# A change to a kernel

A Trainium2 kernel in Tile for eight cores. Each change is traced through the code before it is run; then its result is given, and at the end why.

## The inputs

From the reference program:

~~~python
D_MODEL = 1024
BATCH = 1
SEQ = 512
DEPTH = 1
D_RNN = D_MODEL
RNN_BLOCKS = 8
RNN_BLOCK_W = D_RNN // RNN_BLOCKS
CONV_RNN = 4
RG_LRU_C = 8.0
DIFF_HEADS = 4
DIFF_HEAD_DIM = 64
DIFF_QK = DIFF_HEADS * 2 * DIFF_HEAD_DIM
DIFF_WIDTH = DIFF_HEADS * 2 * DIFF_HEAD_DIM
FOX_HEADS = 8
FOX_HEAD_DIM = 64
FOX_WIDTH = FOX_HEADS * FOX_HEAD_DIM
N_BUCKETS = 32
MAX_EXACT = N_BUCKETS // 2
MAX_DISTANCE = 128
Q_BLOCK = 128
D_FF = ((8 * D_MODEL // 3 + 127) // 128) * 128
CONV_FFN = 3
N_BRANCH = 3
EPS = 1e-6
IN_WIDTHS = (D_RNN, D_RNN, DIFF_QK, DIFF_QK, DIFF_WIDTH, FOX_WIDTH, FOX_WIDTH, FOX_WIDTH, FOX_HEADS, N_BRANCH * D_MODEL)
N_IN = int(sum(IN_WIDTHS))
IN_SPLITS = tuple(int(v) for v in np.cumsum(IN_WIDTHS)[:-1])
kernel_name = "hybrid_rglru_diffattn_fox_gated_trunk"
~~~

The reference program's inputs, by name, type and shape, before any split over the cores:

~~~text
x: bfloat16 [1, 512, 1024]
norm1_g: bfloat16 [1, 1024]
w_in: bfloat16 [1, 1024, 8200]
rnn_conv_w: bfloat16 [1, 4, 1024]
rnn_conv_b: bfloat16 [1, 1024]
rg_w_r: bfloat16 [1, 8, 128, 128]
rg_b_r: bfloat16 [1, 1024]
rg_w_i: bfloat16 [1, 8, 128, 128]
rg_b_i: bfloat16 [1, 1024]
rg_a: bfloat16 [1, 1024]
diff_lq1: bfloat16 [1, 64]
diff_lk1: bfloat16 [1, 64]
diff_lq2: bfloat16 [1, 64]
diff_lk2: bfloat16 [1, 64]
diff_subln_g: bfloat16 [1, 128]
rel_bias: bfloat16 [32, 4]
fox_b_f: bfloat16 [1, 8]
gate_b: bfloat16 [1, 3, 1024]
w_br_rnn: bfloat16 [1, 1024, 1024]
w_br_diff: bfloat16 [1, 512, 1024]
w_br_fox: bfloat16 [1, 512, 1024]
w_out: bfloat16 [1, 1024, 1024]
norm2_g: bfloat16 [1, 1024]
ffn_up: bfloat16 [1, 1024, 5632]
ffn_conv_w: bfloat16 [1, 3, 5632]
ffn_conv_b: bfloat16 [1, 5632]
ffn_down: bfloat16 [1, 2816, 1024]
final_g: bfloat16 [1024]
~~~

## The kernel

This version passes the check below. Parts that the changes do not touch are left out, as marked.

~~~python
import math
import numpy as np
import ml_dtypes
import concourse.bass as bass
import concourse.tile as tile
from concourse import mybir
BF = mybir.dt.bfloat16
F32 = mybir.dt.float32
HF = mybir.dt.float16
A = mybir.AluOpType
AF = mybir.ActivationFunctionType
AX = mybir.AxisListType
C8 = ("core_a", "core_b", "hbm")
NEG = -1.0e30
LNEXP = "natural_log_exp_and_others"
TANHEXP = "exp_and_others"
def input_shard_spec():
    return {
        "rnn_conv_w": (None, None, C8),
        "rnn_conv_b": (None, C8),
        "rg_w_r": (None, C8, None, None),
        "rg_b_r": (None, C8),
# ... lines 23 to 36 left out
def _bucket(n):
    if n < 16:
        return n
    v = 16 + int(np.float32(np.log(np.float32(n) / np.float32(16.0))) / np.float32(math.log(8.0)) * np.float32(16.0))
    return min(v, 31)
def _consts():
    i = np.arange(128)
    ident = (i[:, None] == i[None, :]).astype(np.float32)
    anti = (i[:, None] + i[None, :] == 127).astype(np.float32)
    mask = np.where(i[None, :] > i[:, None], NEG, 0.0).astype(np.float32)
    tri = (i[:, None] <= i[None, :]).astype(np.float32)
    pack = np.concatenate([ident, anti, mask, tri], axis=1).astype(ml_dtypes.bfloat16)
    oh = np.zeros((33, 768), np.float32)
    for y in range(767):
# ... lines 51 to 56 left out
def kernel(tc, ins, outs):
    nc = tc.nc
    out = outs[0]
    ins = {k: v[tuple(slice(None) for _ in v.shape)] for k, v in ins.items()}
    pack, oh = _consts()
    pack_d = nc.inline_tensor(pack, name="cpack")
    oh_d = nc.inline_tensor(oh, name="coh")
    u_d = nc.dram_tensor("u_scratch", [1, 768], BF)
    NH = 2
    W = 512 // NH
    TH = 4 // NH
    LAM0 = 0.8 - 0.6 * math.exp(0.0)
    ROWS = [(0, 128), (128, 128), (256, 96)]
    with tc.sbuf_pool(name="const", bufs=1) as cp, tc.sbuf_pool(name="wts", bufs=1) as wp, \
# ... lines 71 to 73 left out
        x_t = [ap_.tile([128, 1024], BF, name=f"x_t{t}", tag=f"row{t}") for t in range(4)]
        xs = ins["x"][0].rearrange("(t p) c -> p t c", p=128)
        cpk = cp.tile([128, 4, 128], BF, name="cpk")
        mhalf = cp.tile([128, 8], F32, name="mhalf")
        nc.vector.memset(mhalf[:], -0.5)
        for t in (0, 1, 3):
            nc.sync.dma_start(out=x_t[t][:], in_=xs[:, t, :])
        nc.scalar.dma_start(out=cpk[:], in_=pack_d[:, :].rearrange("p (a b) -> p a b", a=4))
        nc.scalar.dma_start(out=x_t[2][:], in_=xs[:, 2, :])
        nc.scalar.preload_act_table_set(LNEXP)
        relc = cp.tile([33, 1], BF, name="relc")
        nc.vector.memset(relc[32:33, :], NEG)
        nc.sync.dma_start(out=relc[0:32, :], in_=ins["rel_bias"])
        oh_sb = cp.tile([33, 768], BF, name="oh_sb")
        nc.sync.dma_start(out=oh_sb[:], in_=oh_d[:, :])
        NP = 12
        prow = cp.tile([NP, 128], BF, name="prow")
        g1row = cp.tile([8, 128], BF, name="g1row")
        nc.gpsimd.dma_start(out=g1row[:], in_=ins["norm1_g"][0].rearrange("(a b) -> a b", b=128))
        nc.gpsimd.dma_start(out=prow[0:1, :], in_=ins["rg_a"])
        nc.gpsimd.dma_start(out=prow[1:5, :], in_=ins["rnn_conv_w"][0])
        nc.gpsimd.dma_start(out=prow[5:6, :], in_=ins["rnn_conv_b"])
        nc.gpsimd.dma_start(out=prow[6:7, :], in_=ins["rg_b_r"])
        nc.gpsimd.dma_start(out=prow[7:8, :], in_=ins["rg_b_i"])
        nc.gpsimd.dma_start(out=prow[8:11, :], in_=ins["gate_b"][0])
        nc.gpsimd.dma_start(out=prow[11:12, :], in_=ins["diff_subln_g"])
        pid = nc.partition_id()
        BUFS = {"mm": 2, "s": 2, "t": 2, "o": 2}
        def psum(tag, shape=(128, 512), dt=F32):
            return pp.tile(list(shape), dt, name=tag, tag=tag, bufs=BUFS[tag])
        def mm_ps(shape=(128, 512)):
            return psum("mm", shape)
        yr_all = [rp.tile([128, 8, 256], HF, name=f"yr_all{c}") for c in range(2)]
        yd_all = [rp.tile([128, 8, 128], HF, name=f"yd_all{c}") for c in range(2)]
        yf_all = [rp.tile([64, 8, 256], HF, name=f"yf_all{c}") for c in range(2)]
        m_all = [rp.tile([128, 8, W], BF, name=f"m_all{c}") for c in range(NH)]
        x1_all = [rp.tile([128, 8, W], BF, name=f"x1_all{c}") for c in range(NH)]
        ss_all = [rp.tile([128, 8, TH], F32, name=f"ss_all{c}") for c in range(NH)]
        h_all = [[rp.tile([ROWS[j][1], 8, W], BF, name=f"h_all{c}_{j}") for j in range(3)] for c in range(NH)]
        x2_all = [rp.tile([128, 8, 128], BF, name=f"x2_all{t}") for t in range(4)]
        ss3_all = [rp.tile([128, 8, 1], F32, name=f"ss3_all{t}") for t in range(4)]
        shared = [*yr_all, *yd_all, *yf_all, *m_all, *x1_all, *ss_all, *[t for l in h_all for t in l], *x2_all, *ss3_all]
        with tc.collective(replica_groups=[list(range(8))], shared_outs=[t[:] for t in shared], sems=NH * 9 + 8) as cc:
            sem_i = [0]
            def ag(dst, src, pat="R p f -> S p R f"):
                k = sem_i[0]
                sem_i[0] += 1
                inc = cc.remote_dma_broadcast_einops(dst, src, remote_sem=cc.sems[k], repeat=pat)
                cc.wait_inc(cc.sems[k], inc, acquire=[dst])
            ident, anti, maskn, tri = (cpk[:, i, :] for i in range(4))
            w_in = ins["w_in"][0]
            def wslice(dst, src, off, n):
                nc.sync.dma_start(out=dst, in_=src[:, bass.ds(off, n)].rearrange("(k p) c -> p k c", p=128))
            def wtile(name, n=128, tag=None):
                return wp.tile([128, 8, n], BF, name=name, tag=tag or name)
            ident16 = cp.tile([128, 128], HF, name="ident16")
            onesb = cp.tile([128, 128], BF, name="onesb")
            nc.vector.memset(onesb[:], 1.0)
            wz = ap_.tile([128, 512], BF, name="wz", tag="kT")
            nc.vector.memset(wz[:], 0.0)
            ccol = ap_.tile([128, 4, 128], HF, name="ccol")
            nc.vector.memset(ccol[:], 0.0)
            qz = [ap_.tile([128, 256], HF, name=f"qz{c}") for c in range(2)]
            for c in range(2):
                nc.vector.memset(qz[c][:], 0.0)
            xp = ap_.tile([128, 515], HF, name="xp")
            nc.vector.memset(xp[:, 0:3], 0.0)
            qaug = ap_.tile([128, 512], HF, name="qaug")
            kaug = ap_.tile([128, 512], HF, name="kaug")
            nc.vector.memset(qaug[:], 0.0)
            for i in range(3):
                wps = psum("o", (128, 512))
                nc.tensor.matmul(wps[:], lhsT=onesb[:], rhs=wz[:], start=True, stop=True)
            ss = ap_.tile([128, 4], F32, name="ss")
            rstd = ap_.tile([128, 4], F32, name="rstd")
            diag = ap_.tile([128, 4, 128], HF, name="diag")
            hT = [ap_.tile([128, 2, 512], HF, name=f"hT{i}", tag=f"hT{i}") for i in range(4)]
            rb = ap_.tile([128, 512], HF, name="rb")
            ssb = ap_.tile([128, 4], F32, name="ssb")
            junk = [ap_.tile([128, 1024], BF, name="junk", tag=f"a{k}") for k in ("v", "2")]
            def stat(t):
                nc.scalar.activation(junk[0][:, 0:512], x_t[t][:, 0:512], AF.Square, scale=1.0 / 32, accum_out=ss[:, t:t + 1])
                nc.vector.scalar_tensor_tensor(junk[1][:, 0:512], x_t[t][:, 512:1024], 1.0 / 1024, x_t[t][:, 512:1024], A.mult, A.mult, accum_out=ssb[:, t:t + 1])
            def rstd1(h):
                h2 = slice(2 * h, 2 * h + 2)
                nc.vector.scalar_tensor_tensor(ss[:, h2], ss[:, h2], 1e-6, ssb[:, h2], A.add, A.add)
                nc.gpsimd.tensor_tensor(rstd[:, h2], ss[:, h2], mhalf[:, 0:2], A.pow)
            def mkdiag(t):
                nc.vector.tensor_scalar(diag[:, t, :], ident, rstd[:, t:t + 1], None, A.mult)
            def raw_t(t, pss):
                for kp in range(4):
                    for k2 in range(2):
                        kd = kp * 2 + k2
                        nc.tensor.transpose(pss[kp][:, k2, (t % 2) * 128:(t % 2 + 1) * 128], x_t[t][:, kd * 128:(kd + 1) * 128], ident)
            def raw_evac(hh_, pss, kps):
                for kp in kps:
                    dst = hT[kp][:, :, hh_ * 256:(hh_ + 1) * 256]
                    if kp % 2 == 0:
                        nc.vector.tensor_tensor(dst, pss[kp][:], g1[:, 2 * kp:2 * kp + 2].unsqueeze(2).to_broadcast([128, 2, 256]), A.mult)
                    else:
                        for k2 in range(2):
                            kd = 2 * kp + k2
                            nc.scalar.activation(dst[:, k2, :], pss[kp][:, k2, :], AF.Copy, scale=g1[:, kd:kd + 1])
            g1 = cp.tile([128, 8], F32, name="g1")
            stat(0)
            stat(1)
            rstd1(0)
            h0 = [psum(tag, (128, 2, 256), BF) for tag in ("mm", "s", "mm", "s")]
            raw_t(0, h0)
            gps = psum("t", (128, 8), BF)
            nc.tensor.transpose(gps[:], g1row[:], ident[0:8, 0:8])
            nc.vector.tensor_copy(g1[:], gps[:])
            raw_t(1, h0)
            raw_evac(0, h0, range(4))
            h1 = [psum(tag, (128, 2, 256), BF) for tag in ("t", "t", "o", "o")]
            raw_t(2, h1)
            raw_t(3, h1)
            stat(2)
            raw_evac(1, h1, range(4))
            stat(3)
            u_sb = cp.tile([1, 768], BF, name="u_sb")
            for lo, n in ((0, 512), (512, 256)):
                ups_ = psum("s", (1, n))
                nc.tensor.matmul(ups_[:], lhsT=relc[:], rhs=oh_sb[:, lo:lo + n], start=True, stop=True)
                nc.scalar.activation(u_sb[:, lo:lo + n], ups_[:], AF.Copy)
            def ls_a(e, zz):
                nc.vector.scalar_tensor_tensor(e, zz, -1.0, zz, A.mult, A.min)
                nc.scalar.activation(e, e, AF.Exp)
            def ls_b(e):
                nc.scalar.activation(e, e, AF.Ln, bias=1.0)
            def ls_c(dst, e, zz):
                nc.vector.scalar_tensor_tensor(dst, zz, 0.0, e, A.min, A.subtract)
            pps = psum("t", (128, NP), BF)
            nc.tensor.transpose(pps[:], prow[:], ident[0:NP, 0:NP])
            pc = cp.tile([128, NP], F32, name="pc")
# ... lines 209 to 215 left out
            lnh = cp.tile([128, 1], F32, name="lnh")
            nc.gpsimd.memset(lnh[:], math.log(0.5))
            cdiag = cp.tile([128, 4, 128], HF, name="cdiag")
            for j in range(4):
                nc.vector.tensor_scalar(cdiag[:, j, :], ident, cw[:, j:j + 1], None, A.mult)
            z = ap_.tile([128, 4], F32, name="z")
            lsa = cp.tile([128, 1], F32, name="lsa")
            lse1 = cp.tile([128, 1], F32, name="lse1")
# ... lines 224 to 227 left out
            pch = cp.tile([128, 5], F32, name="pch")
            nc.vector.tensor_scalar(pch[:], pc[:, 6:11], 0.5, None, A.mult)
            sgl = cp.tile([128, 1], F32, name="sgl")
            nc.vector.tensor_scalar(sgl[:], pc[:, 11:12], 1.0 - LAM0, None, A.mult)
            ls_c(lsa[:], lse1[:], pc[:, 0:1])
            sp4 = cp.tile([128, 2], F32, name="sp4")
            nc.vector.tensor_scalar(sp4[:, 0:1], lsa[:], 4.0, None, A.mult)
            nc.vector.tensor_scalar(sp4[:, 1:2], lsa[:], 8.0, None, A.mult)
            w_xr, w_v, w_dk, w_dq, w_fqk, w_gr = wtile("w_xr"), wtile("w_v", 193), wtile("w_dk"), wtile("w_dq"), wtile("w_fqk"), wtile("w_gr")
            w_g = wp.tile([128, 8, 3, 128], BF, name="w_g")
            wslice(w_xr[:], w_in, pid * 128, 128)
            wslice(w_v[:, :, 192:193], w_in, pid + 5120, 1)
            wslice(w_v[:, :, 0:128], w_in, (pid // 2) * 128 + 3072, 128)
            wslice(w_v[:, :, 128:192], w_in, pid * 64 + 4608, 64)
            bf_c = cp.tile([128, 1], BF, name="bf_c")
            nc.sync.dma_start(out=bf_c[:], in_=ins["fox_b_f"].to_broadcast([128, 1]))
            wslice(w_dk[:], w_in, (pid // 2) * 128 + 2560, 128)
            wr = wp.tile([128, 2, 128], BF, name="wr")
            nc.sync.dma_start(out=wr[:, 0, :], in_=ins["rg_w_r"][0, 0])
            nc.sync.dma_start(out=wr[:, 1, :], in_=ins["rg_w_i"][0, 0])
            wslice(w_dq[:], w_in, (pid // 2) * 128 + 2048, 128)
            nc.sync.dma_start(out=u_d[:, :], in_=u_sb[:])
            fprow = cp.tile([4, 2, 352], BF, name="fprow")
            nc.sync.dma_start(out=fprow[0:3], in_=ins["ffn_conv_w"][0].rearrange("j (g c) -> j g c", g=2)[:, :, bass.ds(pid * 352, 352)])
            nc.sync.dma_start(out=fprow[3:4], in_=ins["ffn_conv_b"].rearrange("j (g c) -> j g c", g=2)[:, :, bass.ds(pid * 352, 352)])
            prow2 = cp.tile([2, 128], BF, name="prow2")
            nc.sync.dma_start(out=prow2[0:1, :], in_=ins["norm2_g"])
            nc.sync.dma_start(out=prow2[1:2, :], in_=ins["final_g"].unsqueeze(0))
            wslice(w_fqk[:, :, 0:64], w_in, pid * 64 + 3584, 64)
            wslice(w_fqk[:, :, 64:128], w_in, pid * 64 + 4096, 64)
            hank = cp.tile([128, 512], BF, name="hank")
            hsrc = u_d[0, bass.ds(128 - (pid % 2) * 128, 640)]
            nc.sync.dma_start(out=hank[:], in_=bass.AP(hsrc.tensor, hsrc.offset, [[1, 128], [1, 512]]))
            wslice(w_gr[:], w_in, pid * 128 + 1024, 128)
            for b in range(3):
                wslice(w_g[:, :, b, :], w_in, pid * 128 + (5128 + 1024 * b), 128)
            lqk = cp.tile([128, 4, 64], BF, name="lqk")
            for i, n in enumerate(("diff_lq1", "diff_lk1", "diff_lq2", "diff_lk2")):
                nc.gpsimd.dma_start(out=lqk[:, i, :], in_=ins[n].to_broadcast([128, 64]))
            nc.gpsimd.memset(qaug[64:65, :], -1.0)
            nc.gpsimd.memset(qaug[96:97, :], -1.0)
            ups = [ap_.tile([128, 2, 514], HF, name=f"up{j}") for j in range(3)]
            for u in ups:
                nc.gpsimd.memset(u[:, :, 0:2], 0.0)
            def proj(w, ps, ks=range(8), rhs=None):
                for kd in ks:
                    nc.tensor.matmul(ps, lhsT=w[:, kd, :], rhs=(hn(kd) if rhs is None else rhs(kd)), start=(kd == 0), stop=(kd == 7))
            hN = [ap_.tile([128, 2, 512], HF, name=f"hN{i}", tag=f"row{i}") for i in range(4)]
            def norm_h(i):
                nc.vector.tensor_tensor(hN[i][:], hT[i][:], rb[:].unsqueeze(1).to_broadcast([128, 2, 512]), A.mult)
            def hn(kd, sl=slice(None)):
                return hN[kd // 2][:, kd % 2, sl]
            vv = ap_.tile([128, 4, 192], HF, name="vv")
            def vproj(t, tag):
                ps = psum(tag, (128, 193))
                for kd in range(8):
                    nc.tensor.matmul(ps[:], lhsT=hT[kd // 2][:, kd % 2, t * 128:(t + 1) * 128], rhs=w_v[:, kd, :], start=(kd == 0), stop=(kd == 7))
                return ps
            def v_evac(t, ps):
                nc.scalar.activation(vv[:, t, :], ps[:, 0:192], AF.Copy, scale=rstd[:, t:t + 1])
            def z_evac(t, ps):
                nc.vector.scalar_tensor_tensor(z[:, t:t + 1], ps[:, 192:193], rstd[:, t:t + 1], bf_c[:, 0:1], A.mult, A.add)
            fpc = cp.tile([128, 6, 4], F32, name="fpc")
            fdiag = ap_.tile([128, 3, 3, 128], HF, name="fdiag")
            pc2 = cp.tile([128, 2], F32, name="pc2")
            g2c, fgc = pc2[:, 0:1], pc2[:, 1:2]
            gd = cp.tile([128, 128], BF, name="gd")
# ... lines 295 to 309 left out
            def prep_fg():
                nc.gpsimd.tensor_scalar(gd[:], ident, fgc, None, A.mult)
# ... lines 312 to 314 left out
            v_evac(0, v0)
            rps_ = psum("o")
            for t in range(4):
                nc.tensor.matmul(rps_[:, t * 128:(t + 1) * 128], lhsT=onesb[:], rhs=diag[:, t, :], start=True, stop=True)
            nc.vector.tensor_copy(rb[:], rps_[:])
            nc.vector.tensor_tensor(xp[:, 3:515], xr_ps[:], rb[:], A.mult)
# ... lines 321 to 332 left out
            xcb = ap_.tile([128, 512], HF, name="xcb")
            nc.scalar.activation(xcb[:], ps[:], AF.Identity, bias=cb)
            norm_h(1)
            v3 = vproj(3, "t")
            z_evac(3, v3)
            lsg = ap_.tile([128, 4], F32, name="lsg")
            lse4 = ap_.tile([128, 4], F32, name="lse4")
            nc.vector.scalar_tensor_tensor(lse4[:], z[:], -1.0, z[:], A.mult, A.min)
            norm_h(2)
            tri_t = []
            for i in range(2):
                ps = psum("o")
                nc.tensor.matmul(ps[:], lhsT=wr[:, i, :], rhs=xcb[:], start=True, stop=True)
                tt = ap_.tile([128, 512], F32, name=f"tgate{i}", tag=f"tgate{i}")
                nc.scalar.activation(tt[:], ps[:], AF.Tanh, scale=0.5, bias=pch[:, i:i + 1])
                tri_t.append(tt)
            tr, ti = tri_t
# ... lines 350 to 353 left out
            av = ap_.tile([128, 512], F32, name="av", tag="av")
            a2 = ap_.tile([128, 512], F32, name="a2", tag="a2")
            nc.scalar.activation(lse4[:], lse4[:], AF.Exp)
            nc.scalar.activation(lse4[:], lse4[:], AF.Ln, bias=1.0)
            nc.scalar.activation(a2[:], tr[:], AF.Exp, scale=sp4[:, 1:2], bias=sp4[:, 1:2])
            norm_h(3)
            kT = ap_.tile([128, 512], HF, name="kT", tag="kT")
            ps = mm_ps()
            proj(w_dk, ps[:], rhs=lambda kd: hT[kd // 2][:, kd % 2, :])
            nc.vector.tensor_tensor(kT[:], ps[:], rb[:], A.mult)
            ls_c(lsg[:], lse4[:], z[:])
            lsh = ap_.tile([128, 2, 4], HF, name="lsh")
            nc.vector.tensor_copy(lsh[:, 0, :], lsg[:])
            nc.vector.tensor_tensor(lsh[:, 1, :], lsg[:], lsh[:, 0, :], A.subtract)
            ps = mm_ps((128, 256))
            half_pe = pid % 2
            proj(w_dq, ps[:], rhs=lambda kd: hn(kd).rearrange("p (a b i) -> p a b i", a=2, b=2)[:, :, bass.ds(half_pe, 1), :].rearrange("p a b i -> p a (b i)"))
            nc.vector.tensor_scalar(qz[1][64:128, :], ps[64:128, :], 0.125, None, A.mult)
            nc.vector.tensor_scalar(qz[0][0:64, :], ps[0:64, :], 0.125, None, A.mult)
            cps = psum("t", (128, 4))
            for v in range(2):
                nc.tensor.matmul(cps[:], lhsT=tri, rhs=lsh[:, v, :], start=(v == 0), stop=False)
                for t in range(3):
                    nc.tensor.matmul(cps[:, t + 1:4], lhsT=onesb[:], rhs=lsh[:, v, t:t + 1].to_broadcast([128, 3 - t]), start=False, stop=(v == 1 and t == 2))
            nc.vector.tensor_scalar(a2[:], a2[:], 1.0 - 2.0 ** -24, None, A.min)
            nc.vector.tensor_copy(ccol[:, :, 64:65], cps[:].unsqueeze(2))
            nc.vector.tensor_tensor(ccol[:, :, 96:97], cps[:].unsqueeze(2), ccol[:, :, 64:65], A.subtract)
            def unit_s(L, score):
                s = psum("s", (128, L))
                score(s)
                nm = tp.tile([128, 1], F32, name="nm", bufs=4)
                nc.vector.tensor_reduce(nm[:], s[:], AX.X, A.max, negate=True)
                p = tp.tile([128, 512], HF, name="p", bufs=4)
                l = tp.tile([128, 1], F32, name="l", bufs=4)
                nc.scalar.activation(p[:, 0:L], s[:], AF.Exp, bias=nm[:], accum_out=l[:])
                return p, l
            def unit_r(u):
                rl = tp.tile([128, 1], F32, name="rl", bufs=4)
                nc.vector.reciprocal(rl[:], u[1][:])
                return u[0], rl
            def unit_t(L, p, rhs, dt, act):
                pt_ps = psum("t", (128, L), dt)
                for b in range(L // 128):
                    if dt == HF:
                        nc.tensor.transpose(pt_ps[:, b * 128:(b + 1) * 128], p[:, b * 128:(b + 1) * 128], rhs)
                    else:
                        nc.tensor.matmul(pt_ps[:, b * 128:(b + 1) * 128], lhsT=p[:, b * 128:(b + 1) * 128], rhs=rhs, start=True, stop=True)
                pt = tp.tile([128, 512], HF, name="pt", bufs=3)
                if act:
                    nc.scalar.activation(pt[:, 0:L], pt_ps[:], AF.Copy)
                else:
                    nc.vector.tensor_copy(pt[:, 0:L], pt_ps[:])
                return pt
            def d_s(a, c):
                L = 256 if a == 0 else 512
                off = 256 if a == 0 else 0
                def score(s):
                    nc.tensor.matmul(s[:], lhsT=qz[c][:, a * 128:(a + 1) * 128], rhs=kT[:, 0:L], start=True, stop=False)
                    nc.tensor.matmul(s[:], lhsT=anti, rhs=hank[:, off:off + L], start=False, stop=True)
                return unit_s(L, score)
            def d_t(a, u):
                return unit_t(256 if a == 0 else 512, u[0], ident16, HF, False)
            def pv(o, pt, vcols, nb, swap=False):
                for b in range(nb):
                    x_, y_ = pt[:, b * 128:(b + 1) * 128], vv[:, b, vcols]
                    nc.tensor.matmul(o, lhsT=y_ if swap else x_, rhs=x_ if swap else y_, start=(b == 0), stop=(b == nb - 1))
            yd = [ap_.tile([128, 128], HF, name=f"yd{c}") for c in range(2)]
            def d_pv1(a, u, pt):
                o = psum("o", (128, 128))
                pv(o[:], pt, slice(0, 128), 2 + 2 * a)
                rc = tp.tile([128, 1], F32, name="rc")
                nc.vector.tensor_tensor(rc[:], u[1][:], lam[:], A.mult)
                o1 = tp.tile([128, 128], F32, name="o1")
                nc.vector.tensor_scalar(o1[:], o[:], rc[:], None, A.mult)
                return o1
            def d_pv0(a, u, pt, o1):
                o = psum("o", (128, 128))
                pv(o[:], pt, slice(0, 128), 2 + 2 * a)
                od = tp.tile([128, 128], F32, name="od")
                nc.vector.scalar_tensor_tensor(od[:], o[:], u[1][:], o1[:], A.mult, A.subtract)
                return od
            def d_sq(od):
                sso = tp.tile([128, 1], F32, name="sso")
                oj = tp.tile([128, 128], F32, name="oj")
                nc.scalar.activation(oj[:], od[:], AF.Square, scale=1.0 / math.sqrt(128.0), accum_out=sso[:])
                return sso
            def d_rs(sso):
                nc.vector.tensor_scalar(sso[:], sso[:], 1e-6, None, A.add)
                rso = tp.tile([128, 1], F32, name="rso")
                nc.gpsimd.tensor_tensor(rso[:], sso[:], mhalf[:, 0:1], A.pow)
                return rso
            def d_on(od, rso):
                on = tp.tile([128, 128], HF, name="on")
                nc.vector.tensor_scalar(on[:], od[:], rso[:], None, A.mult)
                return on
            def d_out(a, on):
                tps = psum("t", (128, 128), HF)
                nc.tensor.transpose(tps[:], on[:], ident16)
                nc.vector.tensor_scalar(yd[a][:], tps[:], sgl[:], None, A.mult)
                ag(yd_all[a][:], yd[a][:])
            yf = [ap_.tile([64, 256], HF, name=f"yf{c}") for c in range(2)]
            def f_s(i):
                L = 128 * (i + 1)
                def score(s):
                    nc.tensor.matmul(s[:], lhsT=qaug[:, i * 128:(i + 1) * 128], rhs=kaug[:, 0:L], start=True, stop=False)
                    nc.tensor.matmul(s[:, L - 128:L], lhsT=ident, rhs=maskn, start=False, stop=True)
                return unit_s(L, score)
            def f_r(u):
                p, rl = unit_r(u)
                dg = tp.tile([128, 128], HF, name="dgf", bufs=2)
                nc.vector.tensor_scalar(dg[:], ident, rl[:], None, A.mult)
                return p, dg
            def f_t(i, u):
                return unit_t(128 * (i + 1), u[0], u[1][:], F32, True)
            def f_pv(i, pt):
                o = psum("o", (64, 128))
                pv(o[:], pt, slice(128, 192), i + 1, swap=True)
                nc.vector.tensor_copy(yf[i // 2][:, (i % 2) * 128:(i % 2 + 1) * 128], o[:])
                if i % 2 == 1:
                    ag(yf_all[i // 2][:], yf[i // 2][:])
            tg = [ap_.tile([128, 512], HF, name=f"tg{b}") for b in range(3)]
            def gate(b, c):
                cs = slice(c * W, (c + 1) * W)
                ps = mm_ps((128, W))
                proj(w_g[:, :, b, :], ps[:], rhs=lambda kd: hn(kd, cs))
                nc.scalar.activation(tg[b][:, cs], ps[:], AF.Tanh, scale=0.5, bias=pch[:, 2 + b:3 + b])
            hr = ap_.tile([128, 512], F32, name="hr")
            gx = ap_.tile([128, 512], F32, name="gx", tag="hT0")
            gs = ap_.tile([128, 512], F32, name="gs", tag="hT1")
            def rnn_proj(c):
                cs = slice(c * W, (c + 1) * W)
                ps = mm_ps((128, W))
                proj(w_gr, ps[:], rhs=lambda kd: hn(kd, cs))
                nc.scalar.activation(gx[:, cs], ps[:], AF.Copy)
            def rnn_sq(c):
                cs = slice(c * W, (c + 1) * W)
                nc.scalar.activation(gs[:, cs], gx[:, cs], AF.Square, scale=math.sqrt(0.044715))
            def rnn_g1(c):
                cs = slice(c * W, (c + 1) * W)
                nc.vector.scalar_tensor_tensor(gs[:, cs], gs[:, cs], 1.0, gx[:, cs], A.add, A.mult)
            def rnn_tanh(c):
                cs = slice(c * W, (c + 1) * W)
                nc.scalar.activation(gs[:, cs], gs[:, cs], AF.Tanh, scale=math.sqrt(2.0 / math.pi))
                if c == 1:
                    nc.gpsimd.tensor_scalar(gs[:, cs], gs[:, cs], 1.0, None, A.add)
                    nc.gpsimd.tensor_tensor(gs[:, cs], gs[:, cs], gx[:, cs], A.mult)
            def rnn_g2(c):
                cs = slice(c * W, (c + 1) * W)
                nc.vector.scalar_tensor_tensor(gs[:, cs], gs[:, cs], 1.0, gx[:, cs], A.add, A.mult)
            def rnn_scan(c):
                cs = slice(c * W, (c + 1) * W)
                nc.vector.tensor_tensor_scan(hr[:, cs], av[:, cs], ix[:, cs], 0.0 if c == 0 else hr[:, c * W - 1:c * W], A.mult, A.add)
            def rnn_out(c):
                cs = slice(c * W, (c + 1) * W)
                yr = ap_.tile([128, W], HF, name=f"yr{c}")
                nc.vector.scalar_tensor_tensor(yr[:], gs[:, cs], 0.5, hr[:, cs], A.mult, A.mult)
                ag(yr_all[c][:], yr[:])
            w_brd = wp.tile([128, 4, 128], BF, name="w_brd")
            nc.sync.dma_start(out=w_brd[:], in_=ins["w_br_diff"][0].rearrange("(k p) c -> p k c", p=128))
            w_brr = wtile("w_brr", tag="w_xr")
            nc.sync.dma_start(out=w_brr[:], in_=ins["w_br_rnn"][0].rearrange("(k p) c -> p k c", p=128))
            w_brf = wp.tile([64, 8, 128], BF, name="w_brf")
            nc.sync.dma_start(out=w_brf[:], in_=ins["w_br_fox"][0].rearrange("(k p) c -> p k c", p=64))
            w_o = wtile("w_o", tag="w_dk")
            nc.sync.dma_start(out=w_o[:], in_=ins["w_out"][0].rearrange("(k p) c -> p k c", p=128))
            xo_sb = ap_.tile([128, 4, 128], BF, name="xo_sb")
            nc.sync.dma_start(out=xo_sb[:], in_=ins["x"][0][:, bass.ds(pid * 128, 128)].rearrange("(t p) c -> p t c", p=128))
            w_up = wp.tile([128, 8, 2, 352], BF, name="w_up")
            wslice(w_up[:, :, 0, :], ins["ffn_up"][0], pid * 352, 352)
            def load_up1():
                nc.gpsimd.dma_start(out=w_up[:, :, 1, :], in_=ins["ffn_up"][0][:, bass.ds(pid * 352 + 2816, 352)].rearrange("(k p) c -> p k c", p=128))
            w_dn = wp.tile([128, 8, 3, 128], BF, name="w_dn")
            dn = ins["ffn_down"][0].rearrange("(r q) c -> q r c", q=352)
            def load_dn(j):
                o_, n = ROWS[j]
                nc.gpsimd.dma_start(out=w_dn[0:n, :, j, :], in_=dn[o_:o_ + n])
            xoT = ap_.tile([128, 512], BF, name="xoT")
            fgb = cp.tile([128, 128], F32, name="fgb")
            xog = ap_.tile([128, 512], F32, name="xog", tag="hT2")
            g2h = cp.tile([128, 1], F32, name="g2h")
            def prep_xo():
                tps = psum("t", (128, 512), BF)
                for t in range(4):
                    nc.tensor.transpose(tps[:, t * 128:(t + 1) * 128], xo_sb[:, t, :], ident)
                nc.vector.tensor_copy(xoT[:], tps[:])
                nc.vector.tensor_scalar(xog[:], xoT[:], g2c, None, A.mult)
                nc.vector.tensor_scalar(g2h[:], g2c, 0.5, None, A.mult)
            def prep_fgb():
                gps = psum("s", (128, 128))
                nc.tensor.matmul(gps[:], lhsT=onesb[:], rhs=gd[:], start=True, stop=True)
                nc.vector.tensor_copy(fgb[:], gps[:])
            ydv = [y[:].rearrange("p (h b) i -> p h b i", b=2) for y in yd_all]
            bm = {}
            def branches_a(c):
                cs = slice(c * W, (c + 1) * W)
                m0 = ap_.tile([128, W], HF, name=f"m0_{c}")
                m1 = ap_.tile([128, W], HF, name=f"m1_{c}")
                def diff():
                    ps0 = mm_ps((128, W))
                    for h in range(4):
                        nc.tensor.matmul(ps0[:], lhsT=w_brd[:, h, :], rhs=ydv[c][:, h], start=(h == 0), stop=(h == 3))
                    nc.vector.scalar_tensor_tensor(m0[:], tg[1][:, cs], 1.0, ps0[:], A.add, A.mult)
                def rnn():
                    ps1 = mm_ps((128, W))
                    for r in range(8):
                        nc.tensor.matmul(ps1[:], lhsT=w_brr[:, r, :], rhs=yr_all[c][:, r, :], start=(r == 0), stop=(r == 7))
                    nc.vector.scalar_tensor_tensor(m1[:], tg[0][:, cs], 1.0, ps1[:], A.add, A.mult)
                for f in ((diff, rnn) if c == 0 else (rnn, diff)):
                    f()
                nc.vector.tensor_tensor(m0[:], m0[:], m1[:], A.add)
                bm[c] = (m0, m1)
            def branches_b(c):
                cs = slice(c * W, (c + 1) * W)
                m0, m1 = bm[c]
                ps2 = mm_ps((128, W))
                for r in range(8):
                    nc.tensor.matmul(ps2[:], lhsT=w_brf[:, r, :], rhs=yf_all[c][:, r, :], start=(r == 0), stop=(r == 7))
                nc.vector.scalar_tensor_tensor(m1[:], tg[2][:, cs], 1.0, ps2[:], A.add, A.mult)
                mb = ap_.tile([128, W], BF, name=f"mb{c}")
                nc.vector.tensor_tensor(mb[:], m0[:], m1[:], A.add)
                ag(m_all[c][:], mb[:])
            x1n = ap_.tile([128, 4, 128], F32, name="x1n", tag="tgate0")
            x1_ = [None] * NH
            def x1_send(c):
# ... lines 578 to 581 left out
                x1b = ap_.tile([128, W], BF, name=f"x1b{c}")
                nc.vector.scalar_tensor_tensor(x1b[:], ps[:], g2h[:], xog[:, cs], A.mult, A.add)
                ag(x1_all[c][:], x1b[:])
                x1 = ap_.tile([128, W], F32, name=f"x1_{c}", tag=f"mw0_{c}")
                nc.vector.scalar_tensor_tensor(x1[:], ps[:], 0.5, xoT[:, cs], A.mult, A.add)
                x1s = ap_.tile([128, W], HF, name=f"x1s{c}")
# ... lines 588 to 590 left out
            def ss_send(c, x1s):
                sps = psum("o", (128, TH))
                for t in range(TH):
                    nc.tensor.matmul(sps[:, t:t + 1], lhsT=x1s[:, t * 128:(t + 1) * 128], rhs=onesb[:, 0:1], start=True, stop=True)
                ssp = ap_.tile([128, TH], F32, name=f"ssp{c}")
                nc.scalar.activation(ssp[:], sps[:], AF.Copy)
                ag(ss_all[c][:], ssp[:])
            x1h_ = [None] * NH
            def x1_half(c):
                x1h_[c] = ap_.tile([128, W], HF, name=f"x1h{c}")
                nc.gpsimd.tensor_copy(x1h_[c][:], x1_[c][:])
            def x1_nat(c):
                x1h = x1h_[c]
                tps = psum("t", (128, W), HF)
                for t in range(TH):
                    nc.tensor.transpose(tps[:, t * 128:(t + 1) * 128], x1h[:, t * 128:(t + 1) * 128], ident16)
                nc.scalar.activation(x1n[:, c * TH:(c + 1) * TH, :].rearrange("p t c -> p (t c)"), tps[:], AF.Copy)
            rsb = [None] * NH
            dgs = [None] * NH
            def rstd2_a(c):
                ss2 = ap_.tile([128, TH], F32, name=f"ss2_{c}")
                nc.vector.tensor_reduce(ss2[:], ss_all[c][:].rearrange("p r t -> p t r"), AX.X, A.add)
                nc.vector.tensor_scalar(ss2[:], ss2[:], 1.0 / 1024, 1e-6, A.mult, A.add)
                rs2 = ap_.tile([128, TH], F32, name=f"rs2_{c}")
                nc.gpsimd.tensor_tensor(rs2[:], ss2[:], mhalf[:, 0:TH], A.pow)
                dgs[c] = []
                for t in range(TH):
                    dg = tp.tile([128, 128], HF, name="dg", bufs=4)
                    nc.vector.tensor_scalar(dg[:], ident, rs2[:, t:t + 1], None, A.mult)
                    dgs[c].append(dg)
            def rstd2_b(c):
                rps = psum("o", (128, W))
                for t in range(TH):
                    nc.tensor.matmul(rps[:, t * 128:(t + 1) * 128], lhsT=onesb[:], rhs=dgs[c][t][:], start=True, stop=True)
                r_ = ap_.tile([128, W], F32, name=f"rsb{c}", tag=f"mw1_{c}")
                nc.scalar.activation(r_[:], rps[:], AF.Copy)
                rsb[c] = r_
            def up_mm(c, j, gs_=(0, 1), ps=None):
                o_, n = ROWS[j]
                ps = ps if ps is not None else mm_ps((128, 2, W))
                for g in gs_:
                    for kd in range(8):
                        nc.tensor.matmul(ps[0:n, g, :], lhsT=w_up[:, kd, g, o_:o_ + n], rhs=x1_all[c][:, kd, :], start=(kd == 0), stop=(kd == 7))
                return ps
            def up_evac(c, j, ps):
                n, b = ROWS[j][1], c * W
                nc.vector.tensor_tensor(ups[j][0:n, :, 2 + b:2 + b + W], ps[0:n], rsb[c][0:n, :].unsqueeze(1).to_broadcast([n, 2, W]), A.mult)
            def taps(c, j):
                n, b = ROWS[j][1], c * W
                u, k = ups[j], 3 + j
                uv = tp.tile([128, W], HF, name="uv", bufs=3)
                nc.scalar.activation(uv[0:n, :], u[0:n, 1, 2 + b:2 + b + W], AF.Identity, scale=fpc[0:n, k, 2:3], bias=fpc[0:n, k, 3:4])
                nc.vector.scalar_tensor_tensor(uv[0:n, :], u[0:n, 1, 1 + b:1 + b + W], fpc[0:n, k, 1:2], uv[0:n, :], A.mult, A.add)
                nc.vector.scalar_tensor_tensor(uv[0:n, :], u[0:n, 1, b:b + W], fpc[0:n, k, 0:1], uv[0:n, :], A.mult, A.add)
                return uv
            def conv(c, j):
                n, b = ROWS[j][1], c * W
                u = ups[j]
                cps_ = psum("s", (128, W))
                for i in range(3):
                    nc.tensor.matmul(cps_[0:n, :], lhsT=fdiag[0:n, j, i, 0:n], rhs=u[0:n, 0, b + i:b + i + W], start=(i == 0), stop=(i == 2))
                ug = tp.tile([128, W], HF, name="ug", bufs=3)
                nc.scalar.activation(ug[0:n, :], cps_[0:n, :], AF.Gelu_apprx_tanh, bias=fpc[0:n, j, 3:4])
                return ug
            def hsend(c, j, ug, uv):
                n = ROWS[j][1]
                hh = ap_.tile([n, W], BF, name=f"hh{c}{j}")
                nc.vector.tensor_tensor(hh[:], ug[0:n, :], uv[0:n, :], A.mult)
                ag(h_all[c][j][:], hh[:])
            dps = [[None] * TH for _ in range(NH)]
            def down(c, j, ts=None):
                for t in (range(TH) if ts is None else ts):
                    if j == 0:
                        dps[c][t] = psum("to"[c], (128, 128))
                    for r in range(8):
                        nc.tensor.matmul(dps[c][t][:], lhsT=h_all[c][j][:, r, t * 128:(t + 1) * 128], rhs=w_dn[0:ROWS[j][1], r, j, :],
                                         start=(j == 0 and r == 0), stop=(j == 2 and r == 7))
            def x2_send(c, t):
                g = c * TH + t
                x2 = ap_.tile([128, 128], F32, name=f"x2_{g}", tag=f"x2_{g}")
                nc.vector.tensor_tensor(x2[:], dps[c][t][:], x1n[:, g, :], A.add)
                x2b = ap_.tile([128, 128], BF, name=f"x2b{g}")
                ss3 = ap_.tile([128, 1], F32, name=f"ss3_{g}")
                j2 = tp.tile([128, 128], F32, name="j2", tag="oj")
                nc.vector.tensor_tensor(x2b[:], x2[:], fgb[:], A.mult)
                nc.scalar.activation(j2[:], x2[:], AF.Square, scale=1.0 / 32, accum_out=ss3[:])
                ag(ss3_all[g][:], ss3[:])
                ag(x2_all[g][:], x2b[:])
            sd4_ = [None] * 4
            def final_s(g):
                j3 = tp.tile([128, 8], F32, name="j3")
                ss4 = ap_.tile([128, 1], F32, name=f"ss4_{g}")
                nc.scalar.activation(j3[:], ss3_all[g][:, :, 0], AF.Identity, bias=eps8[:], accum_out=ss4[:])
                sd4_[g] = ap_.tile([128, 1], F32, name=f"sd4_{g}")
                nc.scalar.activation(sd4_[g][:], ss4[:], AF.Sqrt)
            def final(g, act=False):
                rs4 = ap_.tile([128, 1], F32, name=f"rs4_{g}")
                nc.vector.reciprocal(rs4[:], sd4_[g][:])
                of_ = ap_.tile([128, 8, 128], BF, name=f"of{g}", tag=f"row{g}")
                if act:
                    nc.scalar.activation(of_[:], x2_all[g][:], AF.Copy, scale=rs4[:])
                else:
                    nc.vector.tensor_scalar(of_[:], x2_all[g][:], rs4[:], None, A.mult)
                nc.sync.dma_start(out=out[0, g * 128:(g + 1) * 128, :], in_=of_[:].rearrange("p r c -> p (r c)"))
            lprod = cp.tile([128, 2, 64], F32, name="lprod")
            nc.vector.tensor_tensor(lprod[:], lqk[:, 0:4:2, :], lqk[:, 1:4:2, :], A.mult)
            lsum = cp.tile([128, 2], F32, name="lsum")
            nc.vector.tensor_reduce(lsum[:], lprod[:], AX.X, A.add)
            nc.scalar.activation(a2[:], a2[:], AF.Ln, scale=-1.0, bias=1.0)
            rnn_proj(0)
            uA1 = d_s(0, 1)
            nc.scalar.activation(a2[:], a2[:], AF.Exp, scale=0.5, bias=lnh[:])
            uA0 = d_s(0, 0)
            cck = psum("o")
            for t in range(4):
                nc.tensor.matmul(cck[:, t * 128:(t + 1) * 128], lhsT=ccol[:, t, :], rhs=ident16, start=True, stop=True)
            nc.scalar.activation(kaug[64:128, :], cck[64:128, :], AF.Copy)
            lexp = cp.tile([128, 2], F32, name="lexp")
            nc.scalar.activation(lexp[:], lsum[:], AF.Exp)
            rnn_sq(0)
            fq_ps = mm_ps()
            proj(w_fqk, fq_ps[:])
            nc.scalar.activation(kaug[0:64, :], fq_ps[64:128, :], AF.Copy)
            nc.scalar.preload_act_table_set(TANHEXP)
            ix = ap_.tile([128, 512], F32, name="ix")
            nc.vector.scalar_tensor_tensor(ix[:], ti[:], 1.0, xcb[:], A.add, A.mult)
            uA1 = unit_r(uA1)
            uA0 = unit_r(uA0)
            nc.vector.tensor_scalar(qaug[0:64, :], fq_ps[0:64, :], 0.125, None, A.mult)
            lam = cp.tile([128, 1], F32, name="lam")
            nc.vector.tensor_tensor(lam[:], lexp[:, 0:1], lexp[:, 1:2], A.subtract)
            nc.vector.tensor_scalar(lam[:], lam[:], LAM0, None, A.add)
            rnn_g1(0)
            ptA1 = d_t(0, uA1)
            ptA0 = d_t(0, uA0)
            gate(1, 0)
            rnn_tanh(0)
            nc.scalar.activation(av[:], tr[:], AF.Exp, scale=sp4[:, 0:1], bias=sp4[:, 0:1])
            o1A = d_pv1(0, uA1, ptA1)
            odA = d_pv0(0, uA0, ptA0, o1A)
            nc.vector.tensor_tensor(ix[:], a2[:], ix[:], A.mult)
            ssA = d_sq(odA)
            rnn_g2(0)
            rsA = d_rs(ssA)
            gate(0, 0)
            uF0 = f_s(0)
            uF1 = f_s(1)
            rnn_scan(0)
            onA = d_on(odA, rsA)
            rnn_out(0)
            gate(2, 0)
            rnn_proj(1)
            rnn_sq(1)
            uF0 = f_r(uF0)
            uF1 = f_r(uF1)
            d_out(0, onA)
            load_up1()
            ptF0 = f_t(0, uF0)
            ptF1 = f_t(1, uF1)
            uB1 = d_s(1, 1)
            uB0 = d_s(1, 0)
            rnn_g1(1)
            f_pv(0, ptF0)
            f_pv(1, ptF1)
            rnn_tanh(1)
            rnn_scan(1)
            load_dn(0)
            load_dn(1)
            load_dn(2)
            uB1 = unit_r(uB1)
            uB0 = unit_r(uB0)
            gate(0, 1)
            gate(1, 1)
            ptB1 = d_t(1, uB1)
            ptB0 = d_t(1, uB0)
            uF2 = f_s(2)
            uF3 = f_s(3)
            o1B = d_pv1(1, uB1, ptB1)
            odB = d_pv0(1, uB0, ptB0, o1B)
            ssB = d_sq(odB)
            branches_a(0)
            rsB = d_rs(ssB)
            uF2 = f_r(uF2)
            uF3 = f_r(uF3)
            branches_b(0)
            rnn_out(1)
            onB = d_on(odB, rsB)
            ptF2 = f_t(2, uF2)
            ptF3 = f_t(3, uF3)
            gate(2, 1)
            d_out(1, onB)
# ... lines 782 to 785 left out
            eps8 = cp.tile([128, 1], F32, name="eps8")
            nc.gpsimd.memset(eps8[:], 1e-6 / 8)
            gdum = cp.tile([128, 1], F32, name="gdum")
            nc.scalar.activation(gdum[:], mhalf[:, 0:1], AF.Gelu_apprx_tanh)
            s0 = x1_send(0)
            x1_half(0)
            branches_a(1)
            ss_send(0, s0)
            branches_b(1)
# ... lines 795 to 838 left out
            down(0, 2)
            x2_send(0, 0)
            x2_send(0, 1)
            down(1, 0)
            down(1, 1)
            final_s(0)
            final(0, True)
            down(1, 2, (0,))
            x2_send(1, 0)
            down(1, 2, (1,))
            x2_send(1, 1)
            final_s(1)
            final(1, True)
            final_s(2)
            final(2)
            final_s(3)
            final(3)
~~~

## The check

Each version is built for the chip and then run in the instruction-level simulator with its race detector on. The run must end, and the outputs must be finite and agree with the reference within bounds. A version can fail by a data race, a semaphore race, a deadlock, NaN or inf, wrong values, a read of memory that it has not written, or a refusal by the build. The simulator fills memory that was never written with NaN and refuses most reads of bytes that still belong to an earlier tile. Tile gives a tile its slot at its first write; tiles of one tag take their slots in the order in which the code first writes them, while other ready work may be reordered; a deadlock over slots is found when the kernel is built.

## Change 1, to the kernel above

~~~diff
--- before.py
+++ after.py
@@ -83,9 +83,7 @@
         nc.scalar.preload_act_table_set(LNEXP)
         relc = cp.tile([33, 1], BF, name="relc")
         nc.vector.memset(relc[32:33, :], NEG)
-        nc.sync.dma_start(out=relc[0:32, :], in_=ins["rel_bias"])
         oh_sb = cp.tile([33, 768], BF, name="oh_sb")
-        nc.sync.dma_start(out=oh_sb[:], in_=oh_d[:, :])
         NP = 12
         prow = cp.tile([NP, 128], BF, name="prow")
         g1row = cp.tile([8, 128], BF, name="g1row")
@@ -188,8 +186,8 @@
             h1 = [psum(tag, (128, 2, 256), BF) for tag in ("t", "t", "o", "o")]
             raw_t(2, h1)
             raw_t(3, h1)
+            raw_evac(1, h1, range(4))
             stat(2)
-            raw_evac(1, h1, range(4))
             stat(3)
             u_sb = cp.tile([1, 768], BF, name="u_sb")
             for lo, n in ((0, 512), (512, 256)):
@@ -236,6 +234,8 @@
             w_xr, w_v, w_dk, w_dq, w_fqk, w_gr = wtile("w_xr"), wtile("w_v", 193), wtile("w_dk"), wtile("w_dq"), wtile("w_fqk"), wtile("w_gr")
             w_g = wp.tile([128, 8, 3, 128], BF, name="w_g")
             wslice(w_xr[:], w_in, pid * 128, 128)
+            nc.sync.dma_start(out=relc[0:32, :], in_=ins["rel_bias"])
+            nc.sync.dma_start(out=oh_sb[:], in_=oh_d[:, :])
             wslice(w_v[:, :, 192:193], w_in, pid + 5120, 1)
             wslice(w_v[:, :, 0:128], w_in, (pid // 2) * 128 + 3072, 128)
             wslice(w_v[:, :, 128:192], w_in, pid * 64 + 4608, 64)
@@ -365,19 +365,12 @@
             lsh = ap_.tile([128, 2, 4], HF, name="lsh")
             nc.vector.tensor_copy(lsh[:, 0, :], lsg[:])
             nc.vector.tensor_tensor(lsh[:, 1, :], lsg[:], lsh[:, 0, :], A.subtract)
+            nc.vector.tensor_scalar(a2[:], a2[:], 1.0 - 2.0 ** -24, None, A.min)
             ps = mm_ps((128, 256))
             half_pe = pid % 2
             proj(w_dq, ps[:], rhs=lambda kd: hn(kd).rearrange("p (a b i) -> p a b i", a=2, b=2)[:, :, bass.ds(half_pe, 1), :].rearrange("p a b i -> p a (b i)"))
             nc.vector.tensor_scalar(qz[1][64:128, :], ps[64:128, :], 0.125, None, A.mult)
             nc.vector.tensor_scalar(qz[0][0:64, :], ps[0:64, :], 0.125, None, A.mult)
-            cps = psum("t", (128, 4))
-            for v in range(2):
-                nc.tensor.matmul(cps[:], lhsT=tri, rhs=lsh[:, v, :], start=(v == 0), stop=False)
-                for t in range(3):
-                    nc.tensor.matmul(cps[:, t + 1:4], lhsT=onesb[:], rhs=lsh[:, v, t:t + 1].to_broadcast([128, 3 - t]), start=False, stop=(v == 1 and t == 2))
-            nc.vector.tensor_scalar(a2[:], a2[:], 1.0 - 2.0 ** -24, None, A.min)
-            nc.vector.tensor_copy(ccol[:, :, 64:65], cps[:].unsqueeze(2))
-            nc.vector.tensor_tensor(ccol[:, :, 96:97], cps[:].unsqueeze(2), ccol[:, :, 64:65], A.subtract)
             def unit_s(L, score):
                 s = psum("s", (128, L))
                 score(s)
@@ -520,8 +513,7 @@
             nc.sync.dma_start(out=xo_sb[:], in_=ins["x"][0][:, bass.ds(pid * 128, 128)].rearrange("(t p) c -> p t c", p=128))
             w_up = wp.tile([128, 8, 2, 352], BF, name="w_up")
             wslice(w_up[:, :, 0, :], ins["ffn_up"][0], pid * 352, 352)
-            def load_up1():
-                nc.gpsimd.dma_start(out=w_up[:, :, 1, :], in_=ins["ffn_up"][0][:, bass.ds(pid * 352 + 2816, 352)].rearrange("(k p) c -> p k c", p=128))
+            wslice(w_up[:, :, 1, :], ins["ffn_up"][0], pid * 352 + 2816, 352)
             w_dn = wp.tile([128, 8, 3, 128], BF, name="w_dn")
             dn = ins["ffn_down"][0].rearrange("(r q) c -> q r c", q=352)
             def load_dn(j):
@@ -698,8 +690,15 @@
             nc.vector.tensor_reduce(lsum[:], lprod[:], AX.X, A.add)
             nc.scalar.activation(a2[:], a2[:], AF.Ln, scale=-1.0, bias=1.0)
             rnn_proj(0)
+            nc.scalar.activation(a2[:], a2[:], AF.Exp, scale=0.5, bias=lnh[:])
+            cps = psum("t", (128, 4))
+            for v in range(2):
+                nc.tensor.matmul(cps[:], lhsT=tri, rhs=lsh[:, v, :], start=(v == 0), stop=False)
+                for t in range(3):
+                    nc.tensor.matmul(cps[:, t + 1:4], lhsT=onesb[:], rhs=lsh[:, v, t:t + 1].to_broadcast([128, 3 - t]), start=False, stop=(v == 1 and t == 2))
+            nc.vector.tensor_copy(ccol[:, :, 64:65], cps[:].unsqueeze(2))
+            nc.vector.tensor_tensor(ccol[:, :, 96:97], cps[:].unsqueeze(2), ccol[:, :, 64:65], A.subtract)
             uA1 = d_s(0, 1)
-            nc.scalar.activation(a2[:], a2[:], AF.Exp, scale=0.5, bias=lnh[:])
             uA0 = d_s(0, 0)
             cck = psum("o")
             for t in range(4):
@@ -710,7 +709,6 @@
             rnn_sq(0)
             fq_ps = mm_ps()
             proj(w_fqk, fq_ps[:])
-            nc.scalar.activation(kaug[0:64, :], fq_ps[64:128, :], AF.Copy)
             nc.scalar.preload_act_table_set(TANHEXP)
             ix = ap_.tile([128, 512], F32, name="ix")
             nc.vector.scalar_tensor_tensor(ix[:], ti[:], 1.0, xcb[:], A.add, A.mult)
@@ -720,9 +718,10 @@
             lam = cp.tile([128, 1], F32, name="lam")
             nc.vector.tensor_tensor(lam[:], lexp[:, 0:1], lexp[:, 1:2], A.subtract)
             nc.vector.tensor_scalar(lam[:], lam[:], LAM0, None, A.add)
-            rnn_g1(0)
             ptA1 = d_t(0, uA1)
             ptA0 = d_t(0, uA0)
+            nc.vector.tensor_copy(kaug[0:64, :], fq_ps[64:128, :])
+            rnn_g1(0)
             gate(1, 0)
             rnn_tanh(0)
             nc.scalar.activation(av[:], tr[:], AF.Exp, scale=sp4[:, 0:1], bias=sp4[:, 0:1])
@@ -737,14 +736,14 @@
             uF1 = f_s(1)
             rnn_scan(0)
             onA = d_on(odA, rsA)
-            rnn_out(0)
             gate(2, 0)
             rnn_proj(1)
             rnn_sq(1)
             uF0 = f_r(uF0)
             uF1 = f_r(uF1)
+            rnn_out(0)
             d_out(0, onA)
-            load_up1()
+            load_dn(0)
             ptF0 = f_t(0, uF0)
             ptF1 = f_t(1, uF1)
             uB1 = d_s(1, 1)
@@ -754,7 +753,6 @@
             f_pv(1, ptF1)
             rnn_tanh(1)
             rnn_scan(1)
-            load_dn(0)
             load_dn(1)
             load_dn(2)
             uB1 = unit_r(uB1)
@@ -765,13 +763,13 @@
             ptB0 = d_t(1, uB0)
             uF2 = f_s(2)
             uF3 = f_s(3)
+            branches_a(0)
             o1B = d_pv1(1, uB1, ptB1)
             odB = d_pv0(1, uB0, ptB0, o1B)
             ssB = d_sq(odB)
-            branches_a(0)
-            rsB = d_rs(ssB)
             uF2 = f_r(uF2)
             uF3 = f_r(uF3)
+            rsB = d_rs(ssB)
             branches_b(0)
             rnn_out(1)
             onB = d_on(odB, rsB)
@@ -842,14 +840,14 @@
             down(1, 0)
             down(1, 1)
             final_s(0)
-            final(0, True)
+            final(0)
             down(1, 2, (0,))
             x2_send(1, 0)
             down(1, 2, (1,))
             x2_send(1, 1)
             final_s(1)
-            final(1, True)
             final_s(2)
+            final_s(3)
+            final(1)
             final(2)
-            final_s(3)
             final(3)
~~~

### Trace

1. The hunks in order.
 - The loads of `relc[0:32, :]` and `oh_sb` leave the early sync queue.
 - `raw_evac(1, h1, range(4))` moves ahead of `stat(2)` (tags "t", "o", `hT0` to `hT3`).
 - The two removed loads return after `wslice(w_xr[:], ...)`.
 - The clamp of `a2` moves ahead of the `w_dq` projection, and the `cps` block (tag "t", into `ccol`) leaves that place.
 - `load_up1` becomes a direct sync load of `w_up[:, :, 1, :]`.
 - The `a2` Exp and the `cps` block now stand before `uA1 = d_s(0, 1)`.
 - `kaug[0:64, :]` goes from a ScalarE copy to a VectorE copy, after `d_t` and before `rnn_g1(0)`.
 - `rnn_out(0)` moves below `f_r`, and `load_dn(0)` takes the place of `load_up1()`.
 - `branches_a(0)` moves ahead of `d_pv1(1, ...)`, and `rsB` moves below `f_r`.
 - The tail swaps two `final` calls to VectorE and groups `final_s`.

2. First hunk with the third: who writes `relc` and `oh_sb` before they are read? The reader is `nc.tensor.matmul(ups_[:], lhsT=relc[:], rhs=oh_sb[:, lo:lo + n], start=True, stop=True)`. It stands in the loop `for lo, n in ((0, 512), (512, 256))`, directly after `stat(3)`. The diff keeps `u_sb = cp.tile(...)` and that loop header as context of the second hunk, near line 192 of the new file. The next hunk starts at line 234 with the unchanged offset of -2, so the loop was not carried down between them. The re-added loads stand near line 237, after the loop.

3. The loop by hand. Trip one has lo=0 and n=512: `lhsT` is `relc`, 33 partitions by 1, and `rhs` is `oh_sb[:, 0:512]`, 33 by 512. In the trace so far `relc` has one write, `nc.vector.memset(relc[32:33, :], NEG)`, which covers row 32 only. Rows 0 to 31 have none. `oh_sb` has only `oh_sb = cp.tile([33, 768], BF, name="oh_sb")`, which writes nothing. Trip two, the last, reads `oh_sb[:, 512:768]` and the same `relc`; it is equally unwritten.

4. Could the later DMA still come first, since ready work may be reordered? Tile derives dependences from the order of accesses in the code. With the matmul traced first, the DMA into `relc[0:32, :]` is a write after a read and waits for the matmul, so it cannot become the matmul's producer. The two queues differ, but the recorded edge runs from matmul to DMA. Could a left-out line write them earlier? The gap at lines 71 to 73 precedes the creation of both tiles, and all other printed gaps before the DMA, 209 to 215 and 224 to 227, follow the matmul. Between the `tile()` calls and the matmul every line is printed, and none writes these bytes. Finding: a read of memory that was never written, on every schedule. For `oh_sb` the tile has not even had the first write that gives it a slot.

5. The symptom deserves care. Unwritten bytes read as NaN, and NaN would pass to `u_sb`, `u_d`, `hank` and the diff scores. The unwritten read itself precedes any value, so it is the earlier form. A builder that insists on a slot could stop over it instead; either way the root is the unwritten read.

6. Second hunk: does `raw_evac` before `stat(2)` lose an input? It reads `pss` written by `raw_t(2, h1)` and `raw_t(3, h1)`, and `g1`, which `nc.vector.tensor_copy(g1[:], gps[:])` wrote. `stat(2)` reads `x_t[2]` and writes `ss[:, 2:3]`; neither touches `hT`. Independent, so it holds.

7. The `a2` clamp: `a2` is written by the Exp with `scale=sp4[:, 1:2]` before it, and `nc.scalar.activation(a2[:], a2[:], AF.Ln, scale=-1.0, bias=1.0)` still comes after. The final Exp with `bias=lnh[:]` follows the Ln in both versions. The order of the chain is kept.

8. `cps`, moved: `lsh` is written before; `ccol[:, :, 64:65]` is written before it is subtracted into column 96; the reader `cck` is later, at `lhsT=ccol[:, t, :]`. The tag "t" has 2 slots, and `cps` is consumed by the two VectorE lines before `d_t(0, uA1)` asks for more. Does the group's `first_mm` clear matter? The first matmul covers all 4 columns with `start=(v == 0)`, and the later ones add; nothing in the group changed.

9. `nc.vector.tensor_copy(kaug[0:64, :], fq_ps[64:128, :])` has one PSUM input and an SBUF output, which the Trainium skill's PSUM page allows VectorE to read. Start partitions are 64 and 0, and there is only one input, so the rule on two SBUF inputs in different quadrants does not reach it. The first reader is `f_s(0)` at `rhs=kaug[:, 0:L]`, later in the code. Slots of "mm": `rnn_proj(0)` takes one and `fq_ps` the other; `gate(1, 0)` takes the first back, and `gate(0, 0)` can take the `fq_ps` slot after both its readers. Those readers are traced earlier and depend on none of these gates, so no cycle forms.

10. `w_up[:, :, 1, :]` is now loaded with `wslice` from column `pid * 352 + 2816`, 352 wide, the same source and destination. No call of `load_up1` remains, since the diff removes it. `load_dn(0)` is defined before its use, and its destination differs by j from the other two.

11. `rnn_out(0)` later: `gs` and `hr` in columns 0 to 255 are written by `rnn_g2(0)` and `rnn_scan(0)`; the interposed `rnn_proj(1)` and `rnn_sq(1)` write columns 256 to 511. The `ag` index is unchanged, since `rnn_out(0)` still precedes `d_out(0, onA)`, so semaphores 0 and 1 keep their payloads.

12. `branches_a(0)` earlier: it waits on `yr_all[0]` and `yd_all[0]`, both sent above it. It reads `tg[1]` and `tg[0]` in half 0, from `gate(1, 0)` and `gate(0, 0)`. Nothing it waits for depends on `d_pv1(1, ...)`. `rsB` only moves past `f_r`, whose `rl` and `dgf` tiles are separate.

13. Tail: `final(0)` takes the `tensor_scalar` branch with a [128, 1] scalar. `final_s(3)` follows `x2_send(1, 1)`, which sends `ss3_all[3]`; `sd4_[1]` to `sd4_[3]` are set before `final(1)` to `final(3)`. Sound.

14. Weighing: the remaining hunks trace clean on the printed lines. One fault is certain on every schedule: the bias matmul reads `oh_sb` and rows 0 to 31 of `relc` before any write, because its loads were moved below it while the matmul stayed. NaN would be its consequence, and a build stop over an unplaced tile the less likely alternative form. The forecast is a failure as an unwritten read.

Verdict before the run: it reads memory that it has not written, or goes out of bounds (chance of passing: 2 in 100).

### Result

The version read memory that it had not written, or went out of bounds.

~~~text
concourse.bass_interp.WorkerFailure: Worker process crashed during simulation: 1 (exit code 1), 2 (exit code 1), 3 (exit code 1), 4 (exit code 1), 5 (exit code 1), 6 (exit code 1), 7 (exit code 1), 8 (exit code 1)
Worker 1 raised RuntimeError: Attempt to read data for sbuf tensor relc_127 (id: 12) accessed memory that's partially uninitialized
(The other workers' errors are in this exception's `raised`, and on stderr.)
~~~

## Trying a fix

Steps 2 to 4 found this fault: worker 1's "relc_127" is `relc`, and "partially uninitialized" fits row 32 set and rows 0 to 31 not. The `ups_` matmuls must follow both loads; moving their loop down keeps the later place in the sync queue.

~~~diff
--- before.py
+++ after.py
@@ -191,8 +191,4 @@
             stat(3)
             u_sb = cp.tile([1, 768], BF, name="u_sb")
-            for lo, n in ((0, 512), (512, 256)):
-                ups_ = psum("s", (1, n))
-                nc.tensor.matmul(ups_[:], lhsT=relc[:], rhs=oh_sb[:, lo:lo + n], start=True, stop=True)
-                nc.scalar.activation(u_sb[:, lo:lo + n], ups_[:], AF.Copy)
             def ls_a(e, zz):
                 nc.vector.scalar_tensor_tensor(e, zz, -1.0, zz, A.mult, A.min)
@@ -237,4 +233,8 @@
             nc.sync.dma_start(out=relc[0:32, :], in_=ins["rel_bias"])
             nc.sync.dma_start(out=oh_sb[:], in_=oh_d[:, :])
+            for lo, n in ((0, 512), (512, 256)):
+                ups_ = psum("s", (1, n))
+                nc.tensor.matmul(ups_[:], lhsT=relc[:], rhs=oh_sb[:, lo:lo + n], start=True, stop=True)
+                nc.scalar.activation(u_sb[:, lo:lo + n], ups_[:], AF.Copy)
             wslice(w_v[:, :, 192:193], w_in, pid + 5120, 1)
             wslice(w_v[:, :, 0:128], w_in, (pid // 2) * 128 + 3072, 128)
~~~

Both operands are now written before the matmuls in code order, so each matmul waits for its loads. `u_sb` is still complete before its store to `u_d` and the later read into `hank`. The two short "s" tiles keep their order behind `h0` and are freed by ScalarE copies, so no slot cycle appears. The remaining risk is a left-out line that reads `u_sb` earlier, or a later fault in the other hunks that this read hid; both look small. Chance of passing: 91 in 100.

The patched version passed the check.

The run confirms that the moved loop reads written bytes and that nothing else in change 1 fails this check; the patched version was not run on a chip. The patch cures the fault and, on the printed lines, adds no data dependence beyond load before read; the loop also moves past the left-out lines 209 to 215 and 224 to 227, for which only the pass speaks. The bias matmuls and the two copies into `u_sb` no longer stand directly after `stat(3)`, the part of the early order that it gives up. No hunk was tested alone.

## Why change 1 failed

The rule comes from how Tile orders accesses: a dependence follows code order, so a load written below a read waits for that read and cannot feed it. Before the change, both loads stood above the loop and were its producers.

A chip would be harmed too: the code gives the matmul leftover SBUF bytes in place of `rel_bias` and the one-hot table, so `u_sb`, then `hank` and the differential scores, would be wrong (not run).

The trace in hindsight. Steps 2 to 4 decided it. Step 4 has one false clause, that "all other printed gaps before the DMA, 209 to 215 and 224 to 227, follow the matmul": the gaps at lines 23 to 36 and 51 to 56 come before it. They lie outside `kernel`, so they cannot write its tiles, and the finding stands. Step 5's doubt is settled: the program was built and the simulator stopped on `relc`, not the builder on `oh_sb`. Steps 6 to 13 found no fault in the other hunks; the first run stopped before it could test most of them, and the patched version passed with all of them in place.

To carry over. When a change moves a load later in a Tile kernel, find the first read that needs the bytes it loads and check that the load still stands above that read in the code. A write to another part of the tile does not supply those bytes.
